# A change to a kernel

A Trainium2 kernel in raw Bass. Each change is traced through the code before it is run; then its result is given, and at the end why.

## The inputs

From the reference program:

~~~python
D_MODEL = 1024
BATCH = 1
SEQ = 256
DEPTH = 2
N_A_LAYERS = DEPTH // 2
N_B_LAYERS = DEPTH - N_A_LAYERS
NORM_EPS = 1e-6
MEM_LEN = 256
MEM_HEADS = 4
MEM_HEAD_DIM = D_MODEL // 8
MEM_WIDTH = MEM_HEADS * MEM_HEAD_DIM
SSD_HEAD_DIM = 64
SSD_INNER = 3 * D_MODEL // 2
SSD_HEADS = SSD_INNER // SSD_HEAD_DIM
SSD_GROUPS = 4
SSD_STATE = 128
CONV_WIDTH = 4
SSD_CHUNK = 128
DT_MIN = 1e-3
DT_MAX = 1e-1
CONV_CH = SSD_INNER + 2 * SSD_GROUPS * SSD_STATE
A_IN_WIDTH = SSD_INNER + CONV_CH + SSD_HEADS + MEM_WIDTH
A_MIX_WIDTH = SSD_INNER + MEM_WIDTH
HEAD_DIM = 64
Q_HEADS = D_MODEL // HEAD_DIM
KV_HEADS = 4
WINDOW = 128
ATTN_BLOCK = 128
ROT_DIM = HEAD_DIM // 4
ROPE_THETA = 500000.0
Q_WIDTH = Q_HEADS * HEAD_DIM
KV_WIDTH = KV_HEADS * HEAD_DIM
B_MIX_WIDTH = Q_WIDTH + MEM_WIDTH
N_EXPERT_GROUPS = 4
EXPERTS_PER_GROUP = 8
N_EXPERTS = N_EXPERT_GROUPS * EXPERTS_PER_GROUP
TOP_K_IN_GROUP = 2
D_EXPERT = D_MODEL // 2
kernel_name = 'yoco_ssd_swa_sink_memory_hmoe'
~~~

The reference program's inputs, by name, type and shape:

~~~text
x: float32 [1, 256, 1024]
mem: float32 [1, 256, 1024]
a_norm_w: float32 [1, 1024]
a_in_w: float32 [1, 1024, 4632]
a_conv_w: float32 [1, 4, 2560]
a_conv_b: float32 [1, 2560]
a_dt_bias: float32 [1, 24]
a_a_log: float32 [1, 24]
a_d_skip: float32 [1, 24]
a_gnorm_w: float32 [1, 1536]
a_out_w: float32 [1, 2048, 1024]
kv_norm_w: float32 [1024]
w_kv: float32 [1024, 512]
b_norm_w: float32 [1, 1024]
b_in_w: float32 [1, 1024, 1536]
b_sinks: float32 [1, 16]
b_out_w: float32 [1, 1536, 1024]
mem_norm_w: float32 [2, 1024]
mem_w_kv: float32 [2, 1024, 1024]
ffn_norm_w: float32 [2, 1024]
router_group_w: float32 [2, 1024, 4]
router_group_b: float32 [2, 4]
router_expert_w: float32 [2, 1024, 32]
router_expert_b: float32 [2, 32]
w_gate: float32 [2, 32, 1024, 512]
w_up: float32 [2, 32, 1024, 512]
w_down: float32 [2, 32, 512, 1024]
final_norm_w: float32 [1024]
~~~

## The kernel

This version passes the check below. Parts that the changes do not touch are left out, as marked.

~~~python
from contextlib import ExitStack
import numpy as np
import concourse.bass as bass
from concourse import mybir
F32 = mybir.dt.float32
I32 = mybir.dt.int32
ALU = mybir.AluOpType
ACT = mybir.ActivationFunctionType
X = mybir.AxisListType.X
P = 128
D = 1024
KD = D // P
SEQ = 256
NT = SEQ // P
EPS = 1e-6
SSD_HEADS, SSD_GROUPS, HP = 24, 4, 64
HG = SSD_HEADS // SSD_GROUPS
INNER = SSD_HEADS * HP
GW = INNER // SSD_GROUPS
CONV_CH = INNER + 2 * SSD_GROUPS * P
NCONV = CONV_CH // P
MEM_HEADS = 4
MEM_SCALE = float(P) ** -0.5
Q_HEADS, KV_HEADS, HD, HALF_ROT = 16, 4, 64, 8
ATT_SCALE = float(HD) ** -0.5
NG, EG = 4, 8
# ... lines 27 to 32 stand in the diff
TOKS = 64
NBANK = 8
# ... lines 35 to 47 stand in the diff
    AT[_f] = (_n, _w)
    _n += _w
SMALL = _n
TILES_A, TILES_B = 15, 7
# ... lines 52 to 55 left out
UNITS_OF = units_of()
NU = len(UNITS_OF)
# ... lines 58 to 63 left out
        for half in range(2):
            for what in ("gate", "up"):
                jobs += [("expert", layer, u, what, half, q) for q in range(P // toks)]
        for half in range(2):
            jobs += [("expert", layer, u, "down", half, q) for q in range(P // toks)]
    return jobs
def place_jobs():
    at, uses = {}, [0] * SLOTS
    def put(job, slot):
        uses[slot] += 1
        at[job] = slot, uses[slot]
    free = list(range(OWN))
    for n in range(TILES_A):
        for half in range(2):
# ... lines 78 to 106 left out
def cut(ap, **sizes):
    (name, size), = sizes.items()
    return ap.rearrange(f"p ({name} z) -> p {name} z", **{name: size})
def spread_last(ap, n):
    return ap.rearrange("p (a o) -> p a o", o=1).broadcast_to([ap.shape[0], ap.shape[1], n])
def spread_mid(ap, n):
    return ap.rearrange("p (o a) -> p o a", o=1).broadcast_to([ap.shape[0], n, ap.shape[1]])
class Core:
    def __init__(self, nc, ins, out, ctx):
        self.nc, self.ins, self.out, self.ctx = nc, ins, out, ctx
        self.small = self.sb("small", SMALL)
        self.h = self.sb("h", NT * D)
        self.xs = self.sb("xs", NT * D)
        self.norm_ss = self.sb("norm_ss", 8)
        self.norm_r = self.sb("norm_r", 8)
# ... lines 122 to 128 left out
        self.units_done = self.sem("units_done")
# ... lines 130 to 136 left out
    def sb(self, name, n, ctx=None):
        return (ctx or self.ctx).enter_context(self.nc.sbuf_tensor(name, [P, n], F32))
# ... lines 139 to 141 left out
    def sem(self, name):
        return self.ctx.enter_context(self.nc.semaphore(name))
# ... lines 144 to 149 left out
        for (stage, _), sem in self.of_stage.items():
            if stage in stages:
                eng.sem_clear(sem)
    def f(self, name, a=0, b=None):
        at, w = AT[name]
        return self.small[:, at + a:at + (w if b is None else b)]
# ... lines 156 to 158 left out
    def cols_at(self, n, k):
        return cut(self.slot(("mixer", n, k // 4)), k=4)[:, k % 4, :]
    def rows_at(self, n, j):
        return cut(self.slot(("mixer", n, j // 2)), j=2)[:, j % 2, :]
    def wait_job(self, eng, job):
        slot, nth = JOB_AT[job]
        eng.wait_ge(self.w_loaded[slot], 16 * nth)
    def wait_tile(self, eng, n):
        for half in range(2):
            self.wait_job(eng, ("mixer", n, half))
    def load_job(self, sp, job, src):
        dst = self.slot(job)
        dst = dst.rearrange("p (a b) -> p a b", a=src.shape[1])
        sp.dma_start(dst, src).then_inc(self.w_loaded[JOB_AT[job][0]], 16)
    def source(self, n):
# ... lines 174 to 177 left out
        def rows(w, i):
# ... lines 179 to 199 left out
    def load_mixer_half(self, sp, n, half):
        src = self.source(n)
        size = src.shape[1] // 2
        self.load_job(sp, ("mixer", n, half), src[:, size * half:size * half + size, :])
    def load_mixer_tile(self, sp, n):
        for half in range(2):
            self.load_mixer_half(sp, n, half)
class Units:
    def __init__(self, core, order, freed, holds=None, first=0):
        self.core, self.freed = core, freed
        holds = holds or {}
        units = [key for key in order if key not in holds]
        self.at = {key: core.first_unit + i for i, key in enumerate(units)}
        assert len(self.at) == len(units)
        core.first_unit += len(units)
        held = [key for keys in holds.values() for key in keys]
        free, user, self.of, self.before = [*range(first, NBANK), *range(first)], {}, {}, {}
        for key in order:
            for k in holds.get(key, [key]):
                if k not in self.of:
                    bank = self.of[k] = free.pop(0)
                    self.before[k] = user.get(bank)
                    user[bank] = k
                    if k not in held:
                        free.append(bank)
            if held and key == held[-1]:
                free += [self.of[k] for k in held]
    def bank(self, key):
        return self.core.banks[self.of[key]]
    def wait_free(self, pe, key):
        if self.before[key]:
            pe.wait_ge(*self.freed(*self.before[key]))
    def wait_done(self, eng, key):
        eng.wait_ge(self.core.units_done, self.at[key] + 1)
def transposes(c, pe, out, blocks, last_inc=True):
    for i, block in enumerate(blocks):
        ins = pe.transpose(out[:, i * P:(i + 1) * P], block, c.f("ident"))
# ... lines 237 to 240 left out
        ins = pe.matmul(out[:, t * 256:(t + 1) * 256], cut(qT, h=4)[:, h, t * P:(t + 1) * P], cut(kT, h=4)[:, h, :],
                        start=True, stop=True)
# ... lines 243 to 245 left out
        ins = pe.matmul(out[:, 0:256], cut(v, m=2)[:, m, h * P:(h + 1) * P], cut(pT, m=2)[:, m, :],
                        start=(m == 0), stop=(m == 1))
# ... lines 248 to 255 left out
        ins = pe.matmul(U.bank(("out", q))[:, :], cut(mT, h=4)[:, h, (q // 2) * P:(q // 2) * P + P],
                        c.rows_at(n, h)[:, 512 * (q % 2):512 * (q % 2) + 512], start=(h == 0), stop=False)
    if h == 3:
        ins.then_inc(s["out_tile"], 1)
# ... lines 260 to 263 left out
        for half in halves:
# ... lines 265 to 273 left out
            some(1, m, (0, 1)).then_inc(s["out_tile"], 1)
    some(t, last, (i % 2,)).then_inc(c.units_done, 1)
    if i == 1:
        some(1, n, (0, 1)).then_inc(s["out_tile"], 1)
def project(c, pe, out, lhsT, rhs, n=KD):
    for k in range(n):
        ins = pe.matmul(out, lhsT(k), rhs(k), start=(k == 0), stop=(k == n - 1))
    ins.then_inc(c.units_done, 1)
class Norm:
    def __init__(self, c, src, at, by_act, by_dve, xs=None):
        self.c, self.src, self.by_act, self.by_dve = c, cut(src, t=NT), by_act, by_dve
        self.xs = cut((c.xs if xs is None else xs)[:, :], t=NT)
        self.ss, self.r = ([v[:, at + t:at + t + 1] for t in range(NT)] for v in (c.norm_ss, c.norm_r))
    def warm(self, act):
        act.activation(self.c.norm_r[:, 6:7], self.c.norm_ss[:, 4:5], ACT.Sqrt)
    def act(self, act, t, steps=3):
        act.activation(self.xs[:, t, :], self.src[:, t, :], ACT.Square, accum_out=self.ss[t]).then_inc(self.by_act, 1)
        act.wait_ge(self.by_dve, steps * t + 1)
        act.activation(self.r[t], self.ss[t], ACT.Sqrt).then_inc(self.by_act, 1)
    def dve(self, dve, t):
        dve.wait_ge(self.by_act, 2 * t + 1)
        dve.tensor_scalar(self.ss[t], self.ss[t], 1.0 / D, EPS, ALU.mult, ALU.add).then_inc(self.by_dve, 1)
        dve.wait_ge(self.by_act, 2 * t + 2)
        dve.reciprocal(self.r[t], self.r[t]).then_inc(self.by_dve, 1)
        dve.wait_ge(self.by_dve, 3 * t + 2)
        dve.tensor_scalar(self.xs[:, t, :].rearrange("q (k p) -> q p k", k=KD), self.src[:, t, :].rearrange("q (p k) -> q p k", k=KD),
                          self.r[t], None, ALU.mult).then_inc(self.by_dve, 1)
# ... lines 301 to 303 left out
def norm_T_units(c, pe, out, i, xs=None):
    xs = (c.xs if xs is None else xs)[:, :].rearrange("q (t k p) -> q t k p", t=NT, k=KD)
    transposes(c, pe, out, [xs[:, t, 2 * i + kk, :] for kk in range(2) for t in range(NT)])
class Router:
    UNITS = [("out", 0), ("out", 1), ("x2T", 0), ("x2T", 1), ("out", 2), ("router", 0), ("out", 3), ("x2T", 2), ("x2T", 3),
             ("router", 1), ("places", 0)]
    SEMS = "h_new n2_act n2_dve x2T_act x2T_dve rw_ready rt_dve rt_act counted"
# ... lines 311 to 313 left out
        self.c, self.U, self.s, self.layer, self.xnT = c, U, s, layer, xnT
        self.ss, self.r = ([v[:, 4 + t:5 + t] for t in range(NT)] for v in (c.norm_ss, c.norm_r))
# ... lines 316 to 323 left out
        return cut(self.xnT, k=KD)[:, 4 * (i % 2):4 * (i % 2) + 4, P * (i // 2):P * (i // 2) + P]
    def pool_weights(self, pool):
        c, w = self.c, self.c.f(f"route_w{self.layer}")
        pool.tensor_tensor(cut(w, k=KD), cut(w, k=KD), spread_last(c.f(f"ffn_rows{self.layer}"), NG + NE), ALU.mult).then_inc(self.s["rw_ready"], 1)
    def act(self, act, key):
        c, U, s = self.c, self.U, self.s
        kind, i = key
        if kind == "x2T" and i % 2 == 0:
            t = i // 2
            U.wait_done(act, key)
            act.activation(self.x2T(i), cut(U.bank(key), k=4), ACT.Copy).then_inc(s["x2T_act"], 1)
            act.wait_ge(s["h_new"], 2 * t + 2)
            h, xs = cut(c.h, t=NT)[:, t, :], cut(c.xs[:, :], t=NT)[:, t, :]
            act.activation(xs, h, ACT.Square, accum_out=self.ss[t]).then_inc(s["n2_act"], 1)
            act.wait_ge(s["n2_dve"], 2 * t + 1)
            act.activation(self.r[t], self.ss[t], ACT.Sqrt).then_inc(s["n2_act"], 1)
            act.wait_ge(s["n2_dve"], 2 * t + 2)
            act.activation(xs.rearrange("q (k p) -> q p k", k=KD), h.rearrange("q (p k) -> q p k", k=KD), ACT.Copy,
                           scale=self.r[t]).then_inc(s["n2_act"], 1)
        elif kind == "places":
            act.wait_ge(s["rt_dve"], self.GROUP_LOGITS)
            act.activation(self.ge, self.ge, ACT.Exp).then_inc(s["rt_act"], 1)
            act.wait_ge(s["rt_dve"], self.TOP_TWO)
            act.activation(self.ed, self.dd, ACT.Exp).then_inc(s["rt_act"], 1)
    def pe(self, pe, key):
        c, U, s = self.c, self.U, self.s
        kind, i = key
# ... lines 351 to 373 left out
    def dve(self, dve, key):
        c, U, s = self.c, self.U, self.s
        kind, i = key
        if kind == "out":
            U.wait_done(dve, key)
            hq = c.h[:, 512 * i:512 * i + 512]
            dve.tensor_tensor(hq, hq, U.bank(key)[:, :], ALU.add).then_inc(s["h_new"], 1)
        elif kind == "x2T" and i % 2:
            t = i // 2
            U.wait_done(dve, key)
            dve.tensor_copy(self.x2T(i), cut(U.bank(key), k=4)).then_inc(s["x2T_dve"], 1)
            dve.wait_ge(s["n2_act"], 3 * t + 1)
            dve.tensor_scalar(self.ss[t], self.ss[t], 1.0 / D, EPS, ALU.mult, ALU.add).then_inc(s["n2_dve"], 1)
            dve.wait_ge(s["n2_act"], 3 * t + 2)
            dve.reciprocal(self.r[t], self.r[t]).then_inc(s["n2_dve"], 1)
        elif kind == "router":
            U.wait_done(dve, key)
            dve.wait_ge(s["n2_dve"], 2 * i + 2)
            dve.scalar_tensor_tensor(out=cut(self.lg, t=NT)[:, i, :], in0=U.bank(key)[:, 0:NG + NE], scalar=self.r[i],
                                     in1=c.f(f"route_b{self.layer}"), op0=ALU.mult, op1=ALU.add).then_inc(s["rt_dve"], 1)
            if i == NT - 1:
                self.choose(dve)
    def choose(self, dve):
        c, U, s = self.c, self.U, self.s
        n = [self.LOGITS]
        def step(ins, used_next=True):
            n[0] += 1
            ins.then_inc(s["rt_dve"], 1)
            if used_next:
                dve.wait_ge(s["rt_dve"], n[0])
# ... lines 404 to 408 left out
        index8 = c.f("index8").rearrange("p (a b e) -> p a b e", a=1, b=1).broadcast_to([P, NT, NG, EG])
# ... lines 410 to 412 left out
        step(dve.tensor_reduce(cut(self.m1, t=NT), lg, X, ALU.max), False)
# ... lines 414 to 424 left out
        step(dve.tensor_reduce(cut(self.i_, t=NT), eq, X, ALU.min), False)
# ... lines 426 to 432 left out
        step(dve.scalar_tensor_tensor(out=l2, in0=o1, scalar=NEG, in1=lg, op0=ALU.mult, op1=ALU.add))
        step(dve.tensor_reduce(cut(self.m2, t=NT), l2, X, ALU.max))
        step(dve.tensor_tensor(eq, l2, per_group(self.m2), ALU.is_ge))
        step(dve.tensor_tensor(eq, eq, index8, ALU.mult))
        step(dve.tensor_reduce(cut(self.i_, t=NT), eq, X, ALU.min))
# ... lines 438 to 444 left out
        step(dve.tensor_reduce(self.gs, cut(self.ge, t=NT), X, ALU.add))
# ... lines 446 to 449 left out
        step(dve.tensor_tensor(cut(self.w1, t=NT), cut(self.w1, t=NT), spread_last(self.gs, NG), ALU.mult))
# ... lines 451 to 455 left out
        key = ("places", 0)
# ... lines 457 to 461 left out
def mixer_a(c):
    ctx = ExitStack()
# ... lines 464 to 472 stand in the diff
        xbcT = sb("xbcT", NCONV * SEQ)
        zs, xtok, xdt, xd, bt, memnT, mkT, mv = c.carve_late(NT * INNER, NT * INNER, 2 * GW, 2 * GW, 512, KD * SEQ, 1024, 1024)
        xdt, xd = ([v[:, i * GW:(i + 1) * GW] for i in range(2)] for v in (xdt, xd))
        xnT = sb("xnT", KD * SEQ)
        mem = memnT
        qT = sb("qT", 1024)
        mT = qT
# ... lines 480 to 488 stand in the diff
        dtx, t_, s_, s2, dt, adt = dtb
        ea, eac, toend, acum = sb("ea", 24), sb("eac", 24), sb("toend", 24), sb("acum", 48)
# ... lines 491 to 499 stand in the diff
        for i in range(len(steps) + 1):
            if i < 8:
                order += [("cb", i), ("A", 2 * i), ("A", 2 * i + 1)]
            order += between[i]
            if i >= 1:
                order += [("st", i - 1)] if i <= 4 else [("yo", i - 5)]
                order += [("yd", i - 1)]
# ... lines 507 to 526 stand in the diff
                return c.units_done, U.at["conv", 4 * n + 3] + 1
            if n < 8:
                return c.units_done, U.at["z", 2 * (n - 5) + 1] + 1
            last = {8: ("q", 3), 9: ("mk", 3), 10: ("mv", 1)}
            if n in last:
                return c.units_done, U.at[last[n]] + 1
            if n < 14:
                return s["out_tile"], n - 10
# ... lines 535 to 541 stand in the diff
        late_free = [U.at["yT", 7]] * 4 + [U.at["mk", 3], U.at["pv", 3]]
# ... lines 543 to 556 stand in the diff
                        sp.wait_ge(*tile_used(prev[1]))
                    c.load_mixer_half(sp, n, half)
            for job in expert_jobs(0)[:FIRST_JOBS]:
                prev, slot = before(job), JOB_AT[job][0]
                if prev:
                    sp.wait_ge(*tile_used(prev[1]))
                else:
                    sp.wait_ge(c.units_done, late_free[slot - OWN] + 1)
# ... lines 565 to 573 stand in the diff
                    R.act(act, key)
                    continue
                if key in squares_at:
                    act.wait_ge(c.units_done, U.at["st", 3] + 1)
                    for st in squares_at[key]:
                        act.wait_ge(s["y_dve"], 2 * st + 2 if st < 4 else 8 + 4 * (st - 4) + 4)
                        if st >= 2:
                            act.wait_ge(s["g_act"], st - 1)
                        act.activation(sq[st % 2], cut(zs, t=NT)[:, st // 4, GW * (st % 4):GW * (st % 4) + GW], ACT.Square,
                                       accum_out=gss[:, st:st + 1]).then_inc(s["g_act"], 1)
                if key == ("outm", 1):
                    act.wait_ge(s["g_dve"], 1)
# ... lines 586 to 610 stand in the diff
                    act.activation(cut(zs, t=NT)[:, i % 2, 512 * (i // 2):512 * (i // 2) + 512], bank[:, :], ACT.Silu).then_inc(s["z_ev"], 1)
                elif kind == "xtok":
                    U.wait_done(act, key)
                    act.activation(cut(xtok, t=NT)[:, i // 3, 512 * (i % 3):512 * (i % 3) + 512], bank[:, :], ACT.Copy).then_inc(s["xtok_ev"], 1)
                elif kind == "bt":
                    U.wait_done(act, key)
                    act.activation(bt[:, :], bank[:, :], ACT.Copy).then_inc(s["bt_ev"], 1)
                elif kind == "ac":
                    act.wait_ge(s["ac_dve"], 2)
                    act.activation(eac[:, :], acum[:, 24:48], ACT.Exp).then_inc(s["ac_act"], 1)
                    act.activation(toend[:, :], toend[:, :], ACT.Exp).then_inc(s["ac_act"], 1)
                elif kind == "q":
                    U.wait_done(act, key)
                    act.activation(cut(qT, h=4)[:, i, :], bank[:, 0:256], ACT.Copy).then_inc(s["q_ev"], 1)
# ... lines 625 to 643 left out
                elif kind == "pT":
                    U.wait_done(act, key)
                    act.activation(pTs, bank[:, :], ACT.Copy).then_inc(s["pt_ev"], 1)
                elif kind == "pv":
                    U.wait_done(act, key)
                    act.activation(cut(mT, h=4)[:, i, :], bank[:, 0:256], ACT.Copy).then_inc(s["pv_ev"], 1)
                elif kind == "yT" and i % 2 == 0:
                    U.wait_done(act, key)
                    for b in range(3):
# ... lines 653 to 660 stand in the diff
        @block.gpsimd
        def _(pool):
            n = [0]
            def step(ins):
                n[0] += 1
                ins.then_inc(s["pool_x"], 1)
            pool.wait_ge(ld_small, 16)
            R.pool_weights(pool)
            pool.wait_ge(s["dt_dve"], 17)
            pool.wait_ge(s["ac_act"], 2)
            pool.wait_ge(s["conv_act"], NCONV)
            for st, (ch, gr) in enumerate(steps):
                pool.wait_ge(s["xtok_ev"], 3 * ch + 3)
                if st >= 2:
                    pool.wait_ge(c.units_done, U.at["yd", st - 2] + 1)
                    pool.wait_ge(s["y_dve"], 2 * (st - 2) + 1 if st - 2 < 4 else 8 + 4 * (st - 6) + 3)
# ... lines 677 to 684 left out
                                        spread_last(c.f("d_skip", HG * gr, HG * gr + HG), HP), ALU.mult))
        def pool_done(st, what):
            base = 3 * st if st < 4 else 12 + 2 * (st - 4)
# ... lines 688 to 694 stand in the diff
                    continue
# ... lines 696 to 724 stand in the diff
                    if i % 2 == 0:
                        c.wait_tile(pe, n)
                    x, t = cut(memnT if kind == "mv" else xnT, k=KD), i % 2
                    project(c, pe, out[:, :], lambda k: x[:, k, t * P:(t + 1) * P], lambda k: c.cols_at(n, k))
                elif kind == "xtok":
                    ch, j = i // 3, 4 * (i % 3)
                    pe.wait_ge(s["conv_act"], j + 4)
                    transposes(c, pe, out, [cut(xbcT, j=NCONV)[:, j + q, ch * P:(ch + 1) * P] for q in range(4)])
                elif kind == "bt":
                    pe.wait_ge(s["conv_act"], NCONV)
                    transposes(c, pe, out, [cut(xbcT, j=NCONV)[:, 12 + q, 0:P] for q in range(4)])
                elif kind == "ac":
                    pe.wait_ge(s["dt_dve"], 17)
# ... lines 738 to 755 stand in the diff
                    attend_scores(c, pe, out, qT, mkT, i)
                elif kind == "pT":
                    pe.wait_ge(s["sm_dve"], 2 * i + 2)
                    transposes(c, pe, out, [cut(ex[i % 2], t=NT)[:, t, m * P:(m + 1) * P] for m in range(2) for t in range(NT)])
                elif kind == "pv":
                    pe.wait_ge(s["pt_ev"], i + 1)
                    pe.wait_ge(s["mv_ev"], 2)
                    attend_values(c, pe, out, mv, pTs, i)
                elif kind == "st":
                    pe.wait_ge(s["bt_ev"], 1)
                    pe.wait_ge(s["pool_x"], pool_done(i, "xw"))
                    pe.matmul(out[:, 0:GW], cut(bt, g=4)[:, i, :], xw[i % 2][:, :], start=True, stop=True).then_inc(c.units_done, 1)
                elif kind == "yo":
                    pe.wait_ge(s["st_ev"], i + 1)
                    pe.matmul(out[:, 0:GW], cut(xbcT, j=NCONV)[:, 16 + i, P:2 * P], cut(state, g=4)[:, i, :],
                              start=True, stop=True).then_inc(c.units_done, 1)
# ... lines 772 to 789 left out
        def _(dve):
            def chain(signal, start=0):
                n = [start]
                def step(ins):
                    n[0] += 1
# ... lines 795 to 802 stand in the diff
                dve.tensor_tensor(cut(E[i % 4], h=3), cut(E[i % 4], h=3), spread_mid(cbm[(i // 2) % 2][:, :], 3),
                                  ALU.mult).then_inc(s["m_dve2"], 1)
            for key in order:
# ... lines 806 to 809 left out
                if key == ("outm", 1):
# ... lines 811 to 815 left out
                    for st, (ch, gr) in enumerate(steps):
                        z = cut(zs, t=NT)[:, ch, GW * gr:GW * gr + GW]
# ... lines 818 to 824 stand in the diff
                    dve.wait_ge(ld_small, 16)
                    step(dve.tensor_tensor(cut(dtx, t=NT), cut(bank[:, 0:48], t=NT), spread_mid(c.f("dt_bias"), NT), ALU.add))
# ... lines 827 to 836 left out
                    step(dve.tensor_scalar(dt[:, :], dtx[:, :], 0.0, None, ALU.max))
                    step(dve.scalar_tensor_tensor(out=dt[:, :], in0=t_[:, :], scalar=2.0, in1=dt[:, :], op0=ALU.mult, op1=ALU.add))
# ... lines 839 to 849 stand in the diff
                                                      in1=a[:, back:], op0=ALU.mult, op1=ALU.add))
                elif kind == "ac":
# ... lines 852 to 855 left out
                elif kind == "memT":
                    dve.wait_ge(s["memT_ev"], 2 * i + 2)
                    dve.tensor_tensor(cut(c.memT1[:, :], k=KD)[:, 2 * i:2 * i + 2, :], cut(bank[:, :], k=2), spread_last(c.f("mem_norm1", 2 * i, 2 * i + 2), SEQ),
                                      ALU.mult).then_inc(s["mem1_dve"], 1)
# ... lines 860 to 862 left out
                elif kind == "cb":
                    U.wait_done(dve, key)
# ... lines 865 to 876 stand in the diff
                    else:
                        dve.wait_ge(s["cb_dve"], (i - 1) // 2 + 1)
# ... lines 879 to 881 left out
                elif kind == "sc":
                    U.wait_done(dve, key)
                    step = chain(s["sm_max"], 2 * i)
                    if i >= 2:
                        dve.wait_ge(c.units_done, U.at["pT", i - 2] + 1)
# ... lines 887 to 893 left out
                elif kind == "yd":
                    ch, gr = steps[i]
# ... lines 896 to 914 left out
class Experts:
# ... lines 916 to 925 left out
    def allocate(self, ctx):
        c, layer = self.c, self.layer
        sb = lambda name, n: c.sb(f"e{layer}_{name}", n, ctx)
# ... lines 929 to 944 left out
    def job_source(self, job, quad):
        if job[0] == "mem":
            _, i, half = job
            return self.c.ins["mem_w_kv"][1].rearrange("(p k) c -> p k c", k=KD)[:, 4 * half:4 * half + 4, 512 * i:512 * i + 512]
        _, _, u, what, half, q = job
        return self.weights(quad[UNITS_OF[u][0]] * IN_QUAD + (UNITS_OF[u][1] + q), what, half)
    def released(self, job):
        if job[0] == "mem":
            return self.s["side_done"], 2 * job[1] + 2
        _, layer, u, what, half, _ = job
# ... lines 955 to 965 left out
    def load_over(self, sp, p, n):
        q = n % 2
        if n < 8:
            half, what = n // 4, ("gate", "up")[n // 2 % 2]
            dst, loaded = cut(self.over_tile(n), k=4), self.o[f"gu{half}_loaded"]
        else:
            half, what = (n - 8) // 2, "down"
            dst, loaded = cut(self.over_tile(n), j=2), self.o[f"down{half}_loaded"]
# ... lines 974 to 983 left out
    def block(self):
        c, layer, s, o = self.c, self.layer, self.s, self.o
        jobs = expert_jobs(layer)
        with c.nc.Block() as block:
            @block.sync
            def _(sp):
# ... lines 990 to 1012 left out
            def _(dve):
# ... lines 1014 to 1035 left out
                    def step(ins):
                        n[0] += 1
                        ins.then_inc(s["ordered"], 1)
                        dve.wait_ge(s["ordered"], n[0])
# ... lines 1040 to 1044 left out
                    step(dve.scalar_tensor_tensor(out=key, in0=full, scalar=16.0, in1=c.f("index8"), op0=ALU.mult, op1=ALU.add))
# ... lines 1046 to 1049 left out
                    step(dve.tensor_tensor(cut(hit, r=q), spread_mid(place, q), spread_last(c.f("index8"), q), ALU.is_equal))
                    step(dve.tensor_tensor(cut(hit, r=q), cut(hit, r=q), spread_mid(c.f("index8"), q), ALU.mult))
# ... lines 1052 to 1261 left out
def mixer_b(c):
    names = ("h_whole x_act x_dve xT_ev xk_dve kv_ev kr_dve kT_ev q_ev qr_dve qT_ev qm_ev as_dve as_act "
             "an_dve an_pool aT_ev av_ev sm_max sm_dve sm_act pt_ev pv_ev out_tile " + Router.SEMS)
    s = c.sems("mixer", names)
    with ExitStack() as ctx:
        sb = lambda name, n: c.sb("b_" + name, n, ctx)
        xkT, qT, kd, kT, ee, exs, pTs, rot, aTs, vt = c.carve_late(KD * SEQ, 8 * SEQ, NT * 512, 4 * SEQ, 4 * 512, 1024, 512, GRAN - 1536, 1024, NT * 256)
        ee = [ee[:, 512 * i:512 * i + 512] for i in range(4)]
        xnT, qtok = sb("xnT", KD * SEQ), sb("qtok", NT * 1024)
        attT = qtok
        qmT = sb("qmT", 1024)
        mkT, mv = c.mkT1, c.mv1
# ... lines 1274 to 1282 left out
        order = [("xT", i) for i in range(4)] + [("q", 0), ("q", 1), ("kv", 0), ("kv", 1), ("qT", 0), ("qT", 1), ("qm", 0), ("kT", 0), ("kT", 1)]
# ... lines 1284 to 1295 left out
        holds = {("outm", h): [("out", i) for i in range(4)] for h in range(4)}
# ... lines 1297 to 1303 left out
        U = Units(c, order, freed, holds, first=4)
        R = Router(c, U, s, 1, xnT, sb("work", 512))
        ss, rr = c.norm_ss[:, 0:NT], c.norm_r[:, 0:NT]
# ... lines 1307 to 1311 left out
                return s["out_tile"], n - B0 - 3
# ... lines 1313 to 1484 left out
        def _(dve):
            def chain(signal, start=0):
                n = [start]
                def step(ins):
                    n[0] += 1
                    ins.then_inc(signal, 1)
                    dve.wait_ge(signal, n[0])
                return step
            def turn(step, x, t, heads):
                a, b = cut(rot_c[:, 0:16 * heads], h=heads), cut(rot_s[:, 0:16 * heads], h=heads)
                step(dve.tensor_tensor(a, x[:, :, 0:16], spread_mid(c.f("cos", 16 * t, 16 * t + 16), heads), ALU.mult))
                step(dve.tensor_tensor(b, x[:, :, 0:16], spread_mid(c.f("sin", 16 * t, 16 * t + 16), heads), ALU.mult))
# ... lines 1497 to 1511 left out
            for key in order:
# ... lines 1513 to 1521 left out
                    dve.tensor_tensor(cut(xkT, k=KD)[:, 2 * i:2 * i + 2, :], cut(bank, k=2), spread_last(c.f("kv_norm", 2 * i, 2 * i + 2), SEQ),
                                      ALU.mult).then_inc(s["xk_dve"], 1)
# ... lines 1524 to 1541 left out
                elif kind == "as":
# ... lines 1543 to 1555 left out
                    sinks = c.f("sinks", 4 * kv + odd, 4 * kv + odd + 3)[:, ::2]
# ... lines 1557 to 1571 left out
def final_norm(c):
# ... lines 1573 to 1575 left out
    ss, r = ([v[:, t:t + 1] for t in range(NT)] for v in (c.norm_ss, c.norm_r))
    with c.nc.Block() as block:
        @block.sync
        def _(sp):
# ... lines 1580 to 1585 left out
        def _(act):
# ... lines 1587 to 1593 left out
        def _(dve):
# ... lines 1595 to 1617 left out
def pack_small(v):
    a = np.zeros((P, SMALL), np.float32)
    def put(name, x):
        at, w = AT[name]
        a[:, at:at + w] = x
    def by_row(w):
        return np.asarray(w).reshape(P, -1)
# ... lines 1625 to 1649 left out
    put("conv_b", np.asarray(v["a_conv_b"][0]).reshape(NCONV, P).T)
    put("gnorm", np.asarray(v["a_gnorm_w"][0]).reshape(INNER // P, P).T)
    put("dt_bias", np.asarray(v["a_dt_bias"][0])[None, :])
# ... lines 1653 to 1665 stand in the diff
        aps[name] = nc.dram_tensor(f"in_{name}", a.shape, mybir.dt.from_np(a.dtype), kind="ExternalInput").ap()
    out = nc.dram_tensor("out", (1, SEQ, D), F32, kind="ExternalOutput").ap()
    build(nc, aps, out)
    result = run_bass_kernel_spmd(nc, [{f"in_{name}": a for name, a in arrays.items()}], core_ids=[0])
    return result.results[0]["out"]
~~~

## The check

Each version is built for the chip and then run in the instruction-level simulator with its race detector on. The run must end, and the outputs must be finite and agree with the reference within bounds. A version can fail by a data race, a semaphore race, a deadlock, NaN or inf, wrong values, a read of memory that it has not written, or a refusal by the build. The simulator fills memory that was never written with NaN and refuses most reads of bytes that still belong to an earlier tile.

## Change 1, to the kernel above

~~~diff
--- before.py
+++ after.py
@@ -27,6 +27,7 @@
 NE = NG * EG
 DE = D // 2
 NEG = -1e30
+DT_ROWS = 32
 GRAN = 2048
 OWN, LATE = 11, 6
 SLOTS = OWN + LATE
@@ -35,13 +36,14 @@
 QUADS, IN_QUAD = 8, 4
 WIDE = 4
 OVER_ROUNDS = 4
-FIELDS = [("ident", P), ("tri", P), ("ones", P), ("iota", SEQ), ("band_prev", P), ("band_cur", P),
-          ("index8", EG), ("cos", NT * 16), ("sin", NT * 16),
-          ("a_norm", KD), ("mem_norm0", KD), ("mem_norm1", KD), ("kv_norm", KD), ("b_norm", KD),
-          ("ffn_norm0", KD), ("ffn_norm1", KD), ("ffn_rows0", KD), ("ffn_rows1", KD), ("conv_w", NCONV * 4), ("conv_b", NCONV), ("gnorm", INNER // P),
-          ("dt_bias", SSD_HEADS), ("a_log", SSD_HEADS), ("d_skip", SSD_HEADS), ("sinks", Q_HEADS),
-          ("route_b0", NG + NE), ("route_b1", NG + NE), ("route_w0", KD * (NG + NE)), ("route_w1", KD * (NG + NE)),
-          ("dt_w", KD * SSD_HEADS)]
+FIRST_FIELDS = [("a_norm", KD), ("ones", P), ("conv_w", NCONV * 4), ("conv_b", NCONV), ("dt_w", KD * DT_ROWS), ("dt_sum", SSD_HEADS),
+                ("dt_bias", SSD_HEADS), ("a_log", SSD_HEADS)]
+FIELDS = FIRST_FIELDS + [
+    ("ident", P), ("tri", P), ("iota", SEQ), ("band_prev", P), ("band_cur", P), ("index8", EG), ("cos", NT * 16), ("sin", NT * 16),
+    ("mem_norm0", KD), ("mem_norm1", KD), ("kv_norm", KD), ("b_norm", KD), ("ffn_norm0", KD), ("ffn_norm1", KD), ("ffn_rows0", KD),
+    ("ffn_rows1", KD), ("gnorm", INNER // P), ("d_skip", SSD_HEADS), ("sinks", Q_HEADS),
+    ("route_b0", NG + NE), ("route_b1", NG + NE), ("route_w0", KD * (NG + NE)), ("route_w1", KD * (NG + NE))]
+FIRST_SMALL = sum(w for _, w in FIRST_FIELDS)
 AT = {}
 _n = 0
 for _f, _w in FIELDS:
@@ -464,9 +466,12 @@
     g = c.ins
     names = ("x_act x_dve xT_ev dt_dve dt_act conv_dve conv_act z_ev q_ev m_act m_dve memT_ev mk_ev mv_ev xtok_ev bt_ev "
              "ac_dve ac_act cb_dve seg_dve exp_act m_dve2 pool_x st_ev y_dve sm_max sm_dve sm_act pt_ev pv_ev g_act g_dve yT_act yT_dve "
-             "out_tile mem1_dve " + Router.SEMS)
+             "out_tile mem1_dve xw_ev sq_dve rb_dve rb_act xn_dve dtp_ev acT_ev acum_stored " + Router.SEMS)
     s = c.sems("mixer", names)
-    ld_small = c.sem("ld_small")
+    ld_first, ld_small = c.sem("ld_first"), c.sem("ld_small")
+    ld_xT = [c.sem(f"ld_xT{half}") for half in range(2)]
+    e_loaded = [c.sem(f"e_loaded{i}") for i in range(4)]
+    acum_rows = c.nc.dram_tensor("acum_rows", (NT * SSD_HEADS, P), F32).ap()
     ld_x, ld_mem = ([c.sem(f"ld_{n}{t}") for t in range(NT)] for n in ("x", "mem"))
     with ctx:
         sb = lambda name, n: c.sb("a_" + name, n, ctx)
@@ -480,9 +485,13 @@
         acc = sb("acc", 3 * SEQ)
         E = [c.xs[:, GW * i:GW * i + GW] for i in range(4)]
         yt = c.xs[:, 4 * GW:5 * GW]
-        cbm = [sb(f"cbm{i}", P) for i in range(2)]
+        cbm2 = sb("cbm", 2 * P)
+        cbm = [cbm2[:, P * i:P * i + P] for i in range(2)]
         xw = [acc[:, i * GW:(i + 1) * GW] for i in range(2)]
         sq = xw
+        xT, xTw, rb = c.memT1, c.xs, cbm2
+        squares, raw, dtT = xbcT[:, 8 * SEQ:16 * SEQ], [xbcT[:, (16 + i) * SEQ:(17 + i) * SEQ] for i in range(4)], xbcT[:, 15 * SEQ:16 * SEQ]
+        acT = qT[0:NT * SSD_HEADS, 0:P]
         state, ex, pTs = xbcT[:, 0:4 * GW], [xbcT[:, 4 * GW + 512 * i:4 * GW + 512 * i + 512] for i in range(2)], xbcT[:, 4 * GW + 1024:4 * GW + 1536]
         yT = xbcT[:, 0:12 * SEQ]
         dtb = [sb(f"dt{i}", 2 * SSD_HEADS) for i in range(6)]
@@ -491,9 +500,9 @@
         smc = sb("smc", 64)
         gss = sb("gss", 8)
         steps = [(ch, gr) for ch in range(NT) for gr in range(SSD_GROUPS)]
-        order = [("xT", i) for i in range(4)] + [("dt", 0)]
-        order += [("conv", j) for j in range(NCONV)]
-        order += [("z", 0), ("xtok", 0), ("xtok", 1), ("xtok", 2), ("bt", 0), ("ac", 0), ("z", 1), ("xtok", 3), ("xtok", 4), ("xtok", 5)]
+        order = [("conv", 0), ("conv", 1), ("ss", 0), ("conv", 2), ("conv", 3), ("dtp", 0), ("conv", 4), ("dt", 0)]
+        order += [("conv", j) for j in range(5, NCONV)]
+        order += [("z", 0), ("xtok", 0), ("xtok", 1), ("xtok", 2), ("bt", 0), ("ac", 0), ("acT", 0), ("z", 1), ("xtok", 3), ("xtok", 4), ("xtok", 5)]
         order += [("z", 2)] + [("memT", i) for i in range(4)] + [("z", 3), ("z", 4)]
         between = [[("z", 5)], [("q", 0)], [("q", 1)], [("q", 2), ("q", 3)], [("mk", 0)], [("mv", 0), ("sc", 0)], [("mv", 1), ("pT", 0)],
                    [("mk", 1), ("pv", 0), ("sc", 1)], [("mk", 2), ("pT", 1), ("sc", 2)]]
@@ -507,20 +516,23 @@
         order += [("mk", 3), ("pv", 1), ("pT", 2), ("sc", 3), ("pv", 2), ("outm", 0), ("pT", 3), ("outm", 1), ("pv", 3), ("outm", 2), ("outm", 3)]
         order += [("yT", i) for i in range(8)] + Router.UNITS
         holds = {("outm", h): [("out", i) for i in range(4)] for h in range(4)}
+        def conv_done(i):
+            return 5 * min(i, 4) + 4 * max(i - 4, 0)
         def freed(kind, i):
             if kind in Router.KINDS:
                 return Router.freed(s, kind, i)
             if kind == "yT":
                 return s["yT_dve" if i % 2 else "yT_act"], i // 2 + 1 if i % 2 else 3 * (i // 2) + 3
-            return {"xT": (s["xT_ev"], 2 * i + 2), "dt": (s["dt_dve"], 1), "conv": (s["conv_dve"], 4 * i + 4),
+            return {"ss": (s["rb_dve"], 1), "dtp": (s["dtp_ev"], 1), "dt": (s["dt_dve"], 1), "conv": (s["conv_dve"], conv_done(i + 1)), "acT": (s["acT_ev"], 1),
                     "xtok": (s["xtok_ev"], i + 1), "bt": (s["bt_ev"], 1), "ac": (s["ac_dve"], 2), "z": (s["z_ev"], i + 1),
                     "q": (s["q_ev"], i + 1), "memT": (s["mem1_dve"], i + 1), "mk": (s["mk_ev"], i + 1),
-                    "mv": (s["mv_ev"], i + 1), "cb": (s["cb_dve"], i + 1), "A": (s["seg_dve"], 3 * i + 3),
+                    "mv": (s["mv_ev"], i + 1), "cb": (s["cb_dve"], i + 1),
                     "sc": (s["sm_act"], 2 * i + 2), "pT": (s["pt_ev"], i + 1), "pv": (s["pv_ev"], i + 1),
                     "st": (s["st_ev"], i + 1), "yo": (s["y_dve"], 8 + 4 * i + 1),
                     "yd": (s["y_dve"], 2 * i + 1 if i < 4 else 8 + 4 * (i - 4) + 2),
                     "out": (s["h_new"], i + 1)}[kind]
-        U = Units(c, order, freed, holds)
+        pe_order = [key for key in order if key[0] != "A"]
+        U = Units(c, pe_order, freed, holds)
         R = Router(c, U, s, 0, xnT, acc)
         def tile_used(n):
             if n < 5:
@@ -535,7 +547,6 @@
             return c.units_done, U.at["out", 3] + 1
         def heads(ap, n=HG):
             return cut(ap, h=n)
-        x_norm = Norm(c, c.h, 0, s["x_act"], s["x_dve"])
         mem_norm = Norm(c, mem, 2, s["m_act"], s["m_dve"])
         squares_at = {("yd", 5): [0, 1, 2], ("yd", 6): [3, 4], ("yd", 7): [5], ("outm", 0): [6, 7]}
         experts = Experts(c, 0)
@@ -543,14 +554,19 @@
         block = ctx.enter_context(c.nc.Block())
         @block.sync
         def _(sp):
-            for t in range(NT):
-                sp.dma_start(cut(c.h, t=NT)[:, t, :], g["x"][0, t * P:(t + 1) * P, :]).then_inc(ld_x[t], 16)
-            sp.dma_start(c.small[:, :], g["small"]).then_inc(ld_small, 16)
-            for n in range(2):
+            sp.dma_start(c.small[:, 0:FIRST_SMALL], g["small"][:, 0:FIRST_SMALL]).then_inc(ld_first, 16)
+            for half in range(2):
+                at = slice(4 * half * SEQ, 4 * (half + 1) * SEQ)
+                sp.dma_start(xT[:, at], g["xT"][:, at]).then_inc(ld_xT[half], 16)
+                c.load_mixer_half(sp, 0, half)
+            sp.dma_start(c.small[:, FIRST_SMALL:], g["small"][:, FIRST_SMALL:]).then_inc(ld_small, 16)
+            for n in range(1, 5):
                 c.load_mixer_tile(sp, n)
             for t in range(NT):
                 sp.dma_start(cut(mem, t=NT)[:, t, :], g["mem"][0, t * P:(t + 1) * P, :]).then_inc(ld_mem[t], 16)
-            for n in range(2, TILES_A):
+            for t in range(NT):
+                sp.dma_start(cut(c.h, t=NT)[:, t, :], g["x"][0, t * P:(t + 1) * P, :]).then_inc(ld_x[t], 16)
+            for n in range(5, TILES_A):
                 for half in range(2):
                     prev = before(("mixer", n, half))
                     if prev:
@@ -565,9 +581,19 @@
                 c.load_job(sp, job, experts.job_source(job, [0]))
         @block.scalar
         def _(act):
-            for t in range(NT):
-                act.wait_ge(ld_x[t], 16)
-                x_norm.act(act, t)
+            act.wait_ge(ld_first, 16)
+            act.activation(c.norm_r[:, 6:7], c.f("ones", 0, 1), ACT.Sqrt)
+            for k in range(KD):
+                act.wait_ge(ld_xT[k // 4], 16)
+                act.activation(cut(xTw, k=KD)[:, k, :], cut(xT, k=KD)[:, k, :], ACT.Copy, scale=c.f("a_norm", k, k + 1)).then_inc(s["xw_ev"], 1)
+            act.wait_ge(s["rb_dve"], 1)
+            act.activation(rb[:, :], rb[:, :], ACT.Sqrt).then_inc(s["rb_act"], 1)
+            def load_decays(st):
+                for i in (2 * st, 2 * st + 1):
+                    ch, gr = steps[st]
+                    row = SSD_HEADS * ch + HG * gr + 3 * (i % 2)
+                    rows = acum_rows[row:row + 3, :].rearrange("(o r) l -> o (r l)", o=1)
+                    act.dma_start(E[i % 4][:, :], rows.broadcast_to([P, GW])).then_inc(e_loaded[i % 4], 16)
             for key in order:
                 kind, i = key
                 if kind in ("out",) + Router.KINDS:
@@ -586,25 +612,34 @@
                     act.activation(gss[:, :], gss[:, :], ACT.Sqrt).then_inc(s["g_act"], 1)
                 if kind == "outm":
                     continue
-                bank = U.bank(key)
-                if kind in ("xT", "memT"):
+                bank = U.bank(key) if kind != "A" else None
+                if kind == "dtp":
+                    U.wait_done(act, key)
+                    act.activation(dtT, bank[:, 0:SEQ], ACT.Copy).then_inc(s["dtp_ev"], 1)
+                    act.wait_ge(ld_small, 16)
+                elif kind == "acT":
+                    U.wait_done(act, key)
+                    act.activation(acT, bank[0:NT * SSD_HEADS, 0:P], ACT.Copy).then_inc(s["acT_ev"], 1)
+                    act.wait_ge(s["acT_ev"], 1)
+                    act.dma_start(acum_rows, acT).then_inc(s["acum_stored"], 16)
+                elif kind == "memT":
                     U.wait_done(act, key)
                     if i == 0:
-                        if kind == "xT":
-                            act.wait_ge(ld_small, 16)
-                        else:
-                            act.wait_ge(s["m_dve"], 6)
-                    dst, w = (xnT, "a_norm") if kind == "xT" else (memnT, "mem_norm0")
+                        act.wait_ge(s["m_dve"], 6)
                     for kk in range(2):
                         k = 2 * i + kk
-                        act.activation(cut(dst, k=KD)[:, k, :], bank[:, kk * 256:(kk + 1) * 256], ACT.Copy,
-                                       scale=c.f(w, k, k + 1)).then_inc(s[kind + "_ev"], 1)
+                        act.activation(cut(memnT, k=KD)[:, k, :], bank[:, kk * 256:(kk + 1) * 256], ACT.Copy,
+                                       scale=c.f("mem_norm0", k, k + 1)).then_inc(s["memT_ev"], 1)
+                    if i == 3:
+                        act.wait_ge(s["acum_stored"], 16)
+                        for st in range(2):
+                            load_decays(st)
                 elif kind == "dt":
                     act.wait_ge(s["dt_dve"], 2)
                     act.activation(t_[:, :], t_[:, :], ACT.Exp, scale=-1.0).then_inc(s["dt_act"], 1)
                     act.activation(ea[:, :], c.f("a_log"), ACT.Exp).then_inc(s["dt_act"], 1)
                 elif kind == "conv":
-                    act.wait_ge(s["conv_dve"], 4 * i + 4)
+                    act.wait_ge(s["conv_dve"], conv_done(i + 1))
                     act.activation(cut(xbcT, j=NCONV)[:, i, :], cut(acc, b=3)[:, i % 3, :], ACT.Silu).then_inc(s["conv_act"], 1)
                 elif kind == "z":
                     U.wait_done(act, key)
@@ -653,8 +688,11 @@
                         j = 3 * (i % 4) + b
                         act.activation(cut(yT, t=NT)[:, i // 4, j * P:(j + 1) * P], bank[:, b * P:(b + 1) * P], ACT.Copy,
                                        scale=c.f("gnorm", j, j + 1)).then_inc(s["yT_act"], 1)
+                elif kind == "yd" and i < 6:
+                    U.wait_done(act, key)
+                    load_decays(i + 2)
                 if key == ("z", 0):
-                    act.wait_ge(c.units_done, U.at["xT", 3] + 1)
+                    act.wait_ge(c.units_done, U.at["conv", 3] + 1)
                     for t in range(NT):
                         act.wait_ge(ld_mem[t], 16)
                         mem_norm.act(act, t)
@@ -688,7 +726,8 @@
             return base + {"xdt": 1, "xw": 2, "xd": 3 if st < 4 else 2}[what]
         @block.tensor
         def _(pe):
-            for key in order:
+            pe.wait_ge(ld_first, 16)
+            for key in pe_order:
                 kind, i = key
                 if kind == "outm":
                     memory_rows(c, pe, U, s, mT, TILES_A - 4, i)
@@ -696,29 +735,42 @@
                 out = U.bank(key)
                 if kind != "out":
                     U.wait_free(pe, key)
-                if kind == "xT":
-                    if i == 0:
-                        pe.wait_ge(ld_small, 16)
-                        pe.wait_ge(s["x_dve"], 6)
-                    norm_T_units(c, pe, out, i)
+                if key == ("conv", 0):
+                    for k in range(KD):
+                        if k % 4 == 0:
+                            c.wait_job(pe, ("mixer", 0, k // 4))
+                        pe.wait_ge(s["xw_ev"], k + 1)
+                        ins = pe.matmul(out[:, 0:256], c.cols_at(0, k)[:, 0:P], cut(xTw, k=KD)[:, k, :], start=(k == 0), stop=(k == KD - 1))
+                    ins.then_inc(c.units_done, 1)
+                elif kind == "ss":
+                    pe.wait_ge(s["sq_dve"], 2)
+                    project(c, pe, out[:, 0:256], lambda k: c.f("ones"), lambda k: cut(squares, k=KD)[:, k, :])
                 elif kind == "memT":
                     if i == 0:
                         pe.wait_ge(s["m_dve"], 6)
+                        pe.wait_ge(ld_small, 16)
                     norm_T_units(c, pe, out, i)
+                elif kind == "dtp":
+                    pe.wait_ge(s["xn_dve"], 2)
+                    for k in range(KD):
+                        q = DT_ROWS * (k % 4)
+                        ins = pe.matmul(out[q:q + DT_ROWS, 0:SEQ], cut(c.f("dt_w"), k=KD)[:, k, :], cut(xnT, k=KD)[:, k, :],
+                                        start=(k < 4), stop=(k >= 4))
+                    ins.then_inc(c.units_done, 1)
                 elif kind == "dt":
-                    pe.wait_ge(s["xT_ev"], 8)
+                    pe.wait_ge(s["dtp_ev"], 1)
                     for t in range(NT):
-                        for k in range(KD):
-                            ins = pe.matmul(out[:, 24 * t:24 * t + 24], cut(xnT, k=KD)[:, k, t * P:(t + 1) * P],
-                                            cut(c.f("dt_w"), k=KD)[:, k, :], start=(k == 0), stop=(k == KD - 1))
+                        ins = pe.matmul(out[:, 24 * t:24 * t + 24], cut(dtT, t=NT)[:, t, :], c.f("dt_sum"), start=True, stop=True)
                     ins.then_inc(c.units_done, 1)
                 elif kind in ("conv", "q", "mk"):
                     n = {"conv": i // 4, "q": 8, "mk": 9}[kind]
                     if i % 4 == 0:
                         c.wait_tile(pe, n)
+                    if key == ("conv", 4):
+                        pe.wait_ge(ld_small, 16)
                     if kind == "mk" and i == 0:
                         pe.wait_ge(s["memT_ev"], 8)
-                    x = cut(memnT if kind == "mk" else xnT, k=KD)
+                    x = cut(memnT if kind == "mk" else xTw if n == 0 else xnT, k=KD)
                     project(c, pe, out[:, 0:256], lambda k: c.cols_at(n, k)[:, P * (i % 4):P * (i % 4) + P], lambda k: x[:, k, :])
                 elif kind in ("z", "mv"):
                     n = 5 + i // 2 if kind == "z" else 10
@@ -738,18 +790,13 @@
                     for ch in range(NT):
                         pe.matmul(out[:, 24 * ch:24 * ch + 24], c.f("tri"), cut(adt, t=NT)[:, ch, :], start=True, stop=True)
                     pe.matmul(out[:, 48:72], c.f("ones"), cut(adt, t=NT)[:, 0, :], start=True, stop=True).then_inc(c.units_done, 1)
+                elif kind == "acT":
+                    pe.matmul(out[0:NT * SSD_HEADS, 0:P], adt[:, :], c.f("tri"), start=True, stop=True).then_inc(c.units_done, 1)
                 elif kind == "cb":
                     ch, gr = steps[i]
                     x = cut(xbcT, j=NCONV)
                     pe.matmul(out[:, 0:P], x[:, 12 + gr, ch * P:(ch + 1) * P], x[:, 16 + gr, ch * P:(ch + 1) * P],
                               start=True, stop=True).then_inc(c.units_done, 1)
-                elif kind == "A":
-                    ch, gr = steps[i // 2]
-                    for hh in range(3):
-                        hd = HG * gr + 3 * (i % 2) + hh
-                        ins = pe.matmul(out[:, hh * P:(hh + 1) * P], cut(adt, t=NT)[:, ch, hd:hd + 1].broadcast_to([P, P]),
-                                        c.f("tri"), start=True, stop=True)
-                    ins.then_inc(c.units_done, 1)
                 elif kind == "sc":
                     pe.wait_ge(s["q_ev"], i + 1)
                     pe.wait_ge(s["mk_ev"], i + 1)
@@ -795,8 +842,22 @@
                     ins.then_inc(signal, 1)
                     dve.wait_ge(signal, n[0])
                 return step
-            for t in range(NT):
-                x_norm.dve(dve, t)
+            for half in range(2):
+                at = slice(4 * half * SEQ, 4 * (half + 1) * SEQ)
+                dve.wait_ge(ld_xT[half], 16)
+                dve.tensor_tensor(squares[:, at], xT[:, at], xT[:, at], ALU.mult).then_inc(s["sq_dve"], 1)
+            dve.wait_ge(ld_first, 16)
+            def norm_x():
+                U.wait_done(dve, ("ss", 0))
+                dve.tensor_scalar(rb[:, :], U.bank(("ss", 0))[:, 0:SEQ], 1.0 / D, EPS, ALU.mult, ALU.add).then_inc(s["rb_dve"], 1)
+                dve.wait_ge(s["rb_act"], 1)
+                dve.reciprocal(rb[:, :], rb[:, :]).then_inc(s["rb_dve"], 1)
+                dve.wait_ge(s["rb_dve"], 2)
+                dve.wait_ge(s["xw_ev"], KD)
+                for half in range(2):
+                    k = slice(4 * half, 4 * half + 4)
+                    dve.tensor_tensor(cut(xnT, k=KD)[:, k, :], cut(xTw[:, :], k=KD)[:, k, :], spread_mid(rb[:, :], 4), ALU.mult).then_inc(s["xn_dve"], 1)
+            norm_x()
             y_step = chain(s["y_dve"])
             def decay_scores(i):
                 dve.wait_ge(s["exp_act"], i + 1)
@@ -818,7 +879,7 @@
                         dve.tensor_scalar(z, z, gss[:, st:st + 1], None, ALU.mult).then_inc(s["g_dve"], 1)
                 if kind == "outm":
                     continue
-                bank = U.bank(key)
+                bank = U.bank(key) if kind != "A" else None
                 if kind == "dt":
                     step = chain(s["dt_dve"])
                     U.wait_done(dve, key)
@@ -839,11 +900,16 @@
                     step(dve.scalar_tensor_tensor(out=cut(adt, t=NT), in0=cut(dt, t=NT), scalar=-1.0, in1=spread_mid(ea[:, :], NT),
                                                   op0=ALU.mult, op1=ALU.mult))
                 elif kind == "conv":
-                    step = chain(s["conv_dve"], 4 * i)
+                    step = chain(s["conv_dve"], conv_done(i))
                     U.wait_done(dve, key)
+                    if i == 4:
+                        dve.wait_ge(ld_small, 16)
                     if i >= 3:
                         dve.wait_ge(s["conv_act"], i - 2)
                     a = cut(acc, b=3)[:, i % 3, :]
+                    if i < 4:
+                        step(dve.tensor_tensor(raw[i], bank[:, 0:SEQ], rb[:, :], ALU.mult))
+                        bank = raw[i]
                     step(dve.tensor_scalar(a, bank[:, 0:SEQ], c.f("conv_w", 4 * i + 3, 4 * i + 4), c.f("conv_b", i, i + 1), ALU.mult, ALU.add))
                     for back in (1, 2, 3):
                         step(dve.scalar_tensor_tensor(out=a[:, back:], in0=bank[:, 0:SEQ - back], scalar=c.f("conv_w", 4 * i + 3 - back, 4 * i + 4 - back),
@@ -865,12 +931,10 @@
                     dve.tensor_tensor(cbm[i % 2][:, :], bank[:, 0:P], c.f("tri"), ALU.mult).then_inc(s["cb_dve"], 1)
                 elif kind == "A":
                     ch, gr = steps[i // 2]
-                    U.wait_done(dve, key)
-                    if i >= 4:
-                        dve.wait_ge(c.units_done, U.at["yd", (i - 4) // 2] + 1)
+                    dve.wait_ge(e_loaded[i % 4], 16 * (i // 4 + 1))
                     for hh in range(3):
                         hd = 24 * ch + HG * gr + 3 * (i % 2) + hh
-                        dve.tensor_scalar(cut(E[i % 4], h=3)[:, hh, :], cut(bank[:, 0:GW], h=3)[:, hh, :], acum[:, hd:hd + 1], 0.0,
+                        dve.tensor_scalar(cut(E[i % 4], h=3)[:, hh, :], cut(E[i % 4], h=3)[:, hh, :], acum[:, hd:hd + 1], 0.0,
                                           ALU.subtract, ALU.min).then_inc(s["seg_dve"], 1)
                     if i == 0:
                         dve.wait_ge(s["cb_dve"], 1)
@@ -1653,13 +1717,17 @@
     put("a_log", np.asarray(v["a_a_log"][0])[None, :])
     put("d_skip", np.asarray(v["a_d_skip"][0])[None, :])
     put("sinks", np.asarray(v["b_sinks"][0])[None, :])
-    put("dt_w", by_row(np.asarray(v["a_in_w"][0])[:, INNER + CONV_CH:INNER + CONV_CH + SSD_HEADS]))
+    dt_w = np.zeros((D, DT_ROWS), np.float32)
+    dt_w[:, 0:SSD_HEADS] = np.asarray(v["a_in_w"][0])[:, INNER + CONV_CH:INNER + CONV_CH + SSD_HEADS]
+    put("dt_w", by_row(dt_w))
+    put("dt_sum", np.tile(np.eye(DT_ROWS)[:, 0:SSD_HEADS], (P // DT_ROWS, 1)))
     return a
 def kernel(**inputs):
     import concourse.bacc as bacc
     from concourse.bass_utils import run_bass_kernel_spmd
     nc = bacc.Bacc("TRN2", target_bir_lowering=False, num_devices=1)
     arrays = {name: np.ascontiguousarray(inputs[name]) for name in INPUTS}
+    arrays["xT"] = np.ascontiguousarray(np.asarray(inputs["x"])[0].T).reshape(P, KD * SEQ)
     arrays["small"] = pack_small({k: np.asarray(x) for k, x in inputs.items()})
     aps = {}
     for name, a in arrays.items():
~~~

### Trace

1. Hunks in diff order.
 - Constants: `DT_ROWS`. `FIELDS` is reordered, `FIRST_SMALL` marks a prefix, `dt_w` widens from 24 to 32 columns per k, and `dt_sum` is new.
 - Names: adds semaphores `xw_ev`, `sq_dve`, `rb_dve`, `rb_act`, `xn_dve`, `dtp_ev`, `acT_ev`, `acum_stored`, `ld_first`, `ld_xT`, `e_loaded`, and the DRAM tensor `acum_rows`.
 - Buffers: `xT` on `c.memT1`, `xTw` on `c.xs`, `rb` on `cbm2`; `squares`, `raw`, `dtT` in `xbcT`; `acT` in `qT`.
 - Order: `xT` units go; `ss`, `dtp`, `acT` come. `A` leaves `pe_order`. `freed` and `conv_done` change.
 - `x_norm` is removed.
 - SP: loads reordered; `c.h` is loaded after `mem`.
 - ACT: weighting, the square root of `rb`, `load_decays`, new branches; the x norm goes.
 - PE: conv 0, `ss`, `dtp`, `dt`, `acT`; the `A` matmuls go.
 - DVE: squares, `norm_x`, conv with `raw`, `A` in place in `E`.
 - Host: packs `dt_w`, `dt_sum`, `xT`.

2. Layout of the inputs. `xT` is x transposed, (1024, 256), reshaped to [128, 2048], so element d = 8p + k sits at [p, k, s]. `dt_w` through `by_row` gives the same p, k split with 32 columns. Contraction over p and k is consistent with `"q (p k) -> q p k"` in the old norm. The prefix covers `a_norm`, `ones`, `conv_w`, `conv_b`, `dt_w`, `dt_sum`, `dt_bias`, `a_log`: everything read under `ld_first`. `small` grows by 64 + 24 floats, 352 bytes per partition, which is small.

3. conv 0 on PE. For k = 0 and 4 it runs `c.wait_job(pe, ("mixer", 0, k // 4))`, and at each k `pe.wait_ge(s["xw_ev"], k + 1)`. ACT writes block k after `ld_xT[k // 4]`. conv 1 to 3 read the same `xTw` after `xw_ev` reached 8. Their results are multiplied by `rb` per token, which commutes with the projection. Values hold.

4. Norm handshake. DVE writes `squares` (sq_dve 2), PE runs `ss`, DVE writes `rb` (rb_dve 1), ACT takes the root (rb_act 1), DVE inverts (rb_dve 2) and waits on itself, then builds `xnT` after `xw_ev` 8. PE meets `ss` after only conv 0 and conv 1, neither needing DVE. No cycle arises.

5. Does `xbcT` get overwritten too early? `squares` is blocks 8 to 15; `dtT` is block 15, written by ACT after `U.wait_done` on `dtp`, which PE issues after `ss`. The Trainium skill says MATMULs complete in program order, so `ss` has read by then. ACT writes block 8 only after conv 8 has passed through PE and DVE. `raw` is blocks 16 to 19, dead when conv 16 is written. Safe.

6. conv counters: `conv_done(1)` = 5, `conv_done(4)` = 20, `conv_done(5)` = 24, `conv_done(20)` = 84. Chain starts agree: five steps for i < 4, four otherwise. Banks for the first eight units are distinct; conv 5 reuses conv 0's bank and waits for `conv_dve` 5.

7. `dtp`: outputs go to `out[q:q + 32, 0:256]`, q = 0, 32, 64, 96; k < 4 starts each quadrant, k >= 4 adds. The skill's PSUM page clears bits per bank and quadrant, so one start cannot disturb another quadrant. `dt` then sums four row groups with `dt_sum`, [128, 24]. Its t = 1 start clears only bits, and t = 0 is not accumulated into again. Numerically this equals the old product.

8. `acT`: `adt.T @ tri` is [48, 128], row 24ch + head, the same cumulative sums that `A` made by broadcasting. ACT copies to `qT`, waits on `acT_ev`, stores, and waits for `acum_stored` 16 at memT 3 before reading rows back. The `q` evacuation into `qT` follows that wait on ACT. Row for st 5, i = 11: ch 1, gr 1, 24 + 6 + 3 = 33, rows 33 to 35. Right.

9. `E` over `c.xs`. First loads follow memT 3's `U.wait_done`, so the transposes of the memory norm have read `c.xs`; before that, `z` 0 waits for conv 3, and ACT has passed `dtp`, itself after `xn_dve` 2, so `xTw` is dead. Middle trip: yd 0 on ACT issues loads 4 and 5 after PE finished yd 0; DVE waits `e_loaded[0]` at 32. Last: yd 5 issues 14 and 15, with threshold 64. Each semaphore has one transfer in flight.

10. Could ACT waiting at yd j stall the ring? In the order, A 2j+2 precedes yd j, and its load was issued at yd j-1. DVE needing st 2 waits on yd 0, which lies earlier. No cycle appears in the printed lines; the `yd` branch of PE is left out.

11. `c.memT1`: DVE overwrites `xT` at memT after `memT_ev`, raised by ACT after its own reading; DVE's squares are earlier on DVE, and `norm_x` has since waited for `ss`, which PE runs after `sq_dve` 2. Closed.

12. Weight loads: tiles 0 to 4 are ten halves, against 11 own slots. `place_jobs` is partly left out; its start `free = list(range(OWN))` fits first uses.

13. The removed block. The old ACT code held `act.wait_ge(ld_x[t], 16)`, followed by `x_norm.act`. That was also how every later user of `c.h` was ordered after its load: ACT to `x_act` to DVE. Which line now waits on `ld_x`? SP still runs `sp.dma_start(cut(c.h, t=NT)[:, t, :], ...).then_inc(ld_x[t], 16)`. No added line waits on `ld_x`; the definition and this increment are the only printed occurrences left.

14. Who first touches `c.h`? `Router.dve` at `("out", 0)`: `U.wait_done(dve, key)`, then `dve.tensor_tensor(hq, hq, U.bank(key)[:, :], ALU.add)`. `units_done` counts PE matmuls, which do not depend on the `c.h` load. SP's later `tile_used` waits concern tiles. Later weight loads on the same queue are waited for, but the skill's DMA page says completion is not FIFO per issuing engine, so tile 5 landing does not order the load of h. Lines 806 to 809 are left out, four lines apparently holding the dispatch to the router; the diff changes none of them, and before it ACT's wait was enough.

15. So the DMA write of `c.h` and DVE's read and write are unordered. In time the load almost surely lands long before, so values would come out right, but the race detector sees two accesses without an ordering.

16. Weighing. Arithmetic, banks, aliases and handshakes close; the missing `ld_x` wait does not. It is independent of schedule, since no chain exists. The forecast is a data race on `c.h` at the first `out` unit; the residual doubt is a wait in an unseen line or a detector that orders transfers of one queue.

Verdict before the run: it fails with a data race (chance of passing: 17 in 100).

### Result

The version passed the check. It also gave the right result on a Trainium2 chip.

## Why change 1 passed

A near version read memory that it had not written, or went out of bounds:

~~~text
RuntimeError: Attempt to read data for sbuf tensor norm_ss (id: 9) accessed memory that's uninitialized
~~~

From that version to this one:

~~~diff
--- before.py
+++ after.py
@@ -582,9 +582,11 @@
         @block.scalar
         def _(act):
-            act.activation(c.norm_r[:, 6:7], c.norm_ss[:, 4:5], ACT.Sqrt)
             act.wait_ge(ld_first, 16)
+            act.activation(c.norm_r[:, 6:7], c.f("ones", 0, 1), ACT.Sqrt)
             for k in range(KD):
                 act.wait_ge(ld_xT[k // 4], 16)
                 act.activation(cut(xTw, k=KD)[:, k, :], cut(xT, k=KD)[:, k, :], ACT.Copy, scale=c.f("a_norm", k, k + 1)).then_inc(s["xw_ev"], 1)
+            act.wait_ge(s["rb_dve"], 1)
+            act.activation(rb[:, :], rb[:, :], ACT.Sqrt).then_inc(s["rb_act"], 1)
             def load_decays(st):
                 for i in (2 * st, 2 * st + 1):
@@ -612,8 +614,5 @@
                     continue
                 bank = U.bank(key) if kind != "A" else None
-                if kind == "ss":
-                    act.wait_ge(s["rb_dve"], 1)
-                    act.activation(rb[:, :], rb[:, :], ACT.Sqrt).then_inc(s["rb_act"], 1)
-                elif kind == "dtp":
+                if kind == "dtp":
                     U.wait_done(act, key)
                     act.activation(dtT, bank[:, 0:SEQ], ACT.Copy).then_inc(s["dtp_ev"], 1)
~~~

The near version's message names `norm_ss`. The lines that differ are `act.activation(c.norm_r[:, 6:7], c.norm_ss[:, 4:5], ACT.Sqrt)`, first on ACT, against `act.wait_ge(ld_first, 16)` followed by a read of `c.f("ones", 0, 1)`. Column 4 of `norm_ss` is the router's `self.ss`, written far later, so the old operand held nothing. The `ones` field lies in the prefix that `ld_first` covers. The rule comes from the check: no read of unwritten memory.

The moved root matters as well. DVE's `norm_x()` stands before its loop and waits for `rb_act`; ACT's `conv` branch waits for `conv_dve`. With the root in a `("ss", 0)` branch, ACT would stop at `("conv", 0)` first, a cycle (not run, as the read failed earlier). Taking the root before ACT's loop opens it.

The load of `c.h` has no printed `ld_x` wait, yet an ordering likely exists. SP issues it before tile 5; PE's `c.wait_tile(pe, n)` at `("z", 0)` needs tile 5, and `units_done` carries that to DVE. By the Trainium skill's DMA page, each engine's semaphore write lands after all its earlier writes; 128-partition transfers use all 16 engines. Which ordering the detector credited is not shown.

The trace in hindsight. Step 14 went wrong. It took "completion is not FIFO per issuing engine" to mean that "tile 5 landing does not order the load of h". The skill's case there is a later transfer on one engine after one on sixteen. It also says that the increment is strongly ordered after every earlier write of that engine. The printed load of `c.h` spans 128 partitions, and so do the tile destinations; counting engines would have weakened the suspicion. Step 15 then called the accesses unordered, and step 16 said "no chain exists", too strongly.

No step tested the new warm-up, `act.activation(c.norm_r[:, 6:7], c.f("ones", 0, 1), ACT.Sqrt)`; step 2 only listed `ones` in the prefix. Step 4 found no cycle but placed only PE's order; the point that decides is that ACT's `act.wait_ge(s["rb_dve"], 1)` stands before its `conv` branch. The thresholds of steps 6, 8 and 9 recount correctly.

To carry over. When a load loses its own wait, check whether a later transfer on the same queue that is waited for uses all of the same DMA engines before calling it unordered. When a warm-up or a handshake moves to the head of a queue, check that its operand is already written and that no earlier wait on that queue depends on it.
